# A change to a kernel

A Trainium2 kernel in raw Bass. Each change is traced through the code before it is run; then its result is given, and at the end why.

## The inputs

From the reference program:

~~~python
D_MODEL = 1024
BATCH = 1
SEQ = 256
DEPTH = 1
POOL_WINDOWS = (2, 4, 8, 16)
N_POOL_GROUPS = len(POOL_WINDOWS)
POOL_GROUP_DIM = D_MODEL // 8
POOL_WIDTH = N_POOL_GROUPS * POOL_GROUP_DIM
SSD_WIDTH = D_MODEL
SSD_HEAD_DIM = 64
SSD_HEADS = SSD_WIDTH // SSD_HEAD_DIM
SSD_GROUPS = 2
HEADS_PER_GROUP = SSD_HEADS // SSD_GROUPS
SSD_STATE = 128
SSD_CONV = 4
SSD_CHUNK = 128
CONV_DIM = SSD_WIDTH + 2 * SSD_GROUPS * SSD_STATE
MIX_WIDTH = POOL_WIDTH + SSD_WIDTH
IN_PROJ_DIM = POOL_WIDTH + SSD_WIDTH + CONV_DIM + SSD_HEADS
PEER_HEADS = 8
PEER_TOPK = 16
N_KEYS = 128
N_EXPERTS = N_KEYS * N_KEYS
D_KEY = 256
PEER_BLOCK = 128
N_MOD = 6
EPS = 1e-6
CHUNK = 64
LRU_WIDTH = D_MODEL
LRU_HEADS = 8
LRU_HEAD_DIM = LRU_WIDTH // LRU_HEADS
LRU_CONV = 4
LRU_C = 8.0
CONV_WIDTH = D_MODEL
CONV_GROUPS = 8
CONV_K = 3
N_BRANCHES = 2
IN_COLS = 2 * LRU_WIDTH + 3 * CONV_WIDTH + N_BRANCHES * D_MODEL
PEER_NKEYS = 128
PEER_N = PEER_NKEYS * PEER_NKEYS
PEER_DKEY = 256
def setup_inputs(seed=0):
    out = dict(first_inputs(seed))
    for name, value in second_inputs(seed + 1).items():
        if name != "x":
            out[name + "_2"] = value
    return out
def setup_inputs(seed=0):
    import zlib
    import numpy as np
    out = dict(_drawn_inputs(seed))
    spreads = {}
    factors = {'norm_mix': 2.856,
     'norm_ffn': 3.074,
     'pool_b': 3.633,
     'conv_b': 3.037,
     'ssd_norm': 3.465,
     'conv_a_b_2': 2.71,
     'b_a_2': 41.267,
     'b_x_2': 28.609,
     'final_g_2': 23.828,
     'd_skip': 19.202}
    for name, (base, spread) in spreads.items():
        noise = np.random.default_rng([zlib.crc32(name.encode()), seed]).standard_normal(out[name].shape)
        drawn = base * np.exp(spread * noise) if base else spread * noise
        out[name] = __import__('jax').numpy.asarray(drawn.astype(out[name].dtype))
    for name, factor in factors.items():
        out[name] = (out[name] * factor).astype(out[name].dtype)
    return out
~~~

## The kernel

This version passes the check below. Parts that the changes do not touch are left out, as marked.

~~~python
import numpy as np
import concourse.bass as bass
from concourse import mybir
from contextlib import ExitStack
P = 128
D = 1024
KC = D // P
T = 256
TT = T // P
POOL_W = (2, 4, 8, 16)
NPOOL = len(POOL_W)
UPAD = max(POOL_W)
SSD_TILES = 8
XBC_TILES = 12
HEADS = 16
HPG = 8
HD = 64
CH = 128
NCH = T // CH
TAPS = 4
# ... lines 21 to 26 left out
RING = 3
BLK = KC * P
# ... lines 29 to 33 left out
COL = {}
_at = 0
for _n, _w in _COLS:
    COL[_n] = (_at, _w)
    _at += _w
NCOL = _at
CIDENT, CONES, CMASK, CIOTA = 0, P, 2 * P, 3 * P
NCONST = 4 * P
def decoder_kernel(nc, A, out):
# ... lines 43 to 50 left out
    with ctx:
# ... lines 52 to 54 left out
        def S(name):
            if name not in sems:
                sems[name] = ctx.enter_context(nc.semaphore(name))
            return sems[name]
# ... lines 59 to 61 left out
        HC = KC // 2
        def normed(eng, tag, halves=2):
            eng.wait_ge(S("norm_done"), 2 * NORMED.index(tag) + halves)
        def split_ready(eng, tag, halves=2):
            eng.wait_ge(S("h_split"), 2 * SPLITS.index(tag) + halves)
        xT = sb("xT", [P, KC, T])
        h_hi = sb("h_hi", [P, KC, T], fp32r)
        h_lo = sb("h_lo", [P, KC, T], fp32r)
        prm = sb("prm", [P, NCOL])
        cst = sb("cst", [P, NCONST])
        ring = sb("ring", [P, RING, BLK])
# ... lines 73 to 80 left out
        mod = sb("mod", [P, 48])
        cact = sb("cact", [P, 8])
        epsc = sb("epsc", [P, 1])
        lru_s = sb("lru_s", [P, 8, 8])
        PS = [ctx.enter_context(nc.psum_tensor(f"ps{i}", [P, 512], fp32)) for i in range(8)]
        ident = cst[:, CIDENT:CIDENT + P]
# ... lines 87 to 89 left out
        def col(name, i, n=1):
            a = COL[name][0] + i
            return prm[:, a:a + n]
        def region(at, *shape):
            n = int(np.prod(shape))
            v = arena[:, at:at + n]
            if len(shape) == 2:
                return v.rearrange("p (a b) -> p a b", b=shape[1])
# ... lines 98 to 113 stand in the diff
        cbt = region(3328, 2, NCH * P)
        stT = region(3840, D)
        mixT = region(4864, NPOOL + SSD_TILES, T)
        tok = region(7936, 5, HEADS)
        seg = region(8192, 2, T)
        dec = region(8704, 2, T)
        mdec = region(9216, 2, T)
        ecs = region(9728, 2, P)
        cexp = region(9984, 2, P)
# ... lines 123 to 129 stand in the diff
        NC2 = TOPK * TOPK
        cand = region(12288, TT, PH, NC2)
        cand2 = region(16384, TT, PH, NC2)
        vv = region(20480, TT, LISTS, TOPK)
# ... lines 134 to 154 left out
        vb = region(12320, KC, T)
        cbv = region(14368, KC, TAPS_B - 1 + T)
        bb = region(20800, KC, T)
        gg = region(22848, KC, T)
# ... lines 159 to 164 stand in the diff
        first = {}
        def mark(label):
# ... lines 167 to 175 stand in the diff
        for m in range(KC):
            add("w_out", A["w_out"][m][:, 0:BLK])
            add("w_out", A["w_out"][m][:, BLK:BLK + 4 * P], 4 * P)
        PAIRS = NKEYS // 2
        TURNS = (PAIRS - AHEAD) // 2
        def peer_blocks(l):
            mark(f"wq{l}")
# ... lines 183 to 218 left out
        for _, _, _, who in blocks:
# ... lines 220 to 224 left out
        def slot(n):
            return n % RING
# ... lines 227 to 233 left out
        def wait_slot(eng, n):
            m = n - RING
            if m >= 0:
                if blocks[m][3]:
                    wait_parts(eng, m)
                else:
                    eng.wait_ge(S("block_used"), m + 1)
        def make_high(act, m, at=None):
            act.wait_ge(S(f"block_in{slot(m)}"), more_in(at) + 16 * (m // RING + 1))
            if at:
                act.wait_ge(S("block_used"), more(at) + (m - RING + 1))
            elif last_split(m) is not None:
                act.wait_ge(S("block_used"), last_split(m) + 1)
            nc.scalar.activation(ring_hi[:, part_slot(m), :], ring[:, slot(m), :],
                                 ACT.Copy).then_inc(S("high"), 1)
        def make_low(eng, ns, n, at=None):
            eng.wait_ge(S("high"), more(at) + (split_no[n] + 1))
            ns.tensor_tensor(ring_lo[:, part_slot(n), :], ring[:, slot(n), :],
                             ring_hi[:, part_slot(n), :].bitcast(fp32), ALU.subtract)\
                .then_inc(S(f"low_{blocks[n][3]}"), 1)
        def full(eng, n):
            eng.wait_ge(S(f"block_in{slot(n)}"), 16 * (n // RING + 1))
# ... lines 256 to 265 stand in the diff
            def experts(l):
                def table_load(name, i2, m, at=None):
                    if at:
                        sp.wait_ge(S(f"low_{blocks[m - RING][3]}"), more(at) + (low_no[m - RING] + 1))
                        src = A[f"{name}{l}"][ds(i2, 1), :, :].rearrange("a p n -> (a p) n")
                    else:
                        wait_slot(sp, m)
                        src = A[f"{name}{l}"][i2]
                    sp.dma_start(ring[:, slot(m), :], src).then_inc(S(f"block_in{slot(m)}"), 16)
# ... lines 275 to 282 left out
                def z_load(p, at=None):
                    if p >= 3:
                        sp.wait_ge(S(f"wf_ready{l}"), more_pairs(at) + (p - 2))
                    src = A[f"z{l}"][ds(more_pairs(at) + p, 1), :, :].rearrange("a p n -> (a p) n") if at \
                        else A[f"z{l}"][p]
                    sp.dma_start(z_back[p % 3], src).then_inc(S(f"z_in{l}_{p % 3}"), 16)
# ... lines 289 to 292 left out
                sp.wait_ge(S(f"g_ps{l}"), T // 4)
                for k in range(2):
                    sp.wait_ge(S(f"z_out{l}_{k}"), 16 * AHEAD_TOP // 2)
# ... lines 296 to 300 left out
                with sp.Fori(0, 5) as q:
                    for p in range(3, 9):
                        up_loads(p, (q, 12))
                        if p == 8:
                            for k in range(2):
                                sp.wait_ge(S(f"z_out{l}_{k}"), 16 * AHEAD // 2)
# ... lines 307 to 322 left out
                sp.wait_ge(S(f"wf_ready{l}"), AHEAD)
                sp.dma_start(xT[:, :, :], A["x_spill"]).then_inc(S(f"x_back{l}"), 16)
            n = 0
            while n < len(blocks):
                label, src, width, _ = blocks[n]
                if label == "exp":
                    l = 0 if n == first["exp0"] else 1
                    experts(l)
# ... lines 331 to 336 stand in the diff
            sp.wait_ge(S("out_done"), 16)
        @block.tensor
        def _(pe):
            mm = nc.tensor.matmul
            def norm_sum(tag, bank=4):
                for c in range(KC):
                    if c % HC == 0:
                        pe.wait_ge(S("sq_ready"), 2 * NORMS.index(tag) + c // HC + 1)
                    last = mm(PS[bank][:, 0:T], ones, sq[:, c, :], start=(c == 0), stop=(c == KC - 1))
# ... lines 346 to 353 stand in the diff
                last.then_inc(S("ada_ps"), 1)
            def product(psum, stat, move, start, stop):
                (s_hi, s_lo), (m_hi, m_lo) = stat, move
                mm(psum, s_lo, m_hi, start=start, stop=False)
                mm(psum, s_hi, m_lo, start=False, stop=False)
                return mm(psum, s_hi, m_hi, start=False, stop=stop)
            def parts(n, a, b):
                return ring_hi[:, part_slot(n), a:b], ring_lo[:, part_slot(n), a:b]
            def split_linear(n, psum, at=None, tag=None):
                wait_parts(pe, n, at)
                for c in range(KC):
                    if tag and c % HC == 0:
                        split_ready(pe, tag, c // HC + 1)
                    last = product(psum, parts(n, c * P, (c + 1) * P), (h_hi[:, c, :], h_lo[:, c, :]),
                                   c == 0, c == KC - 1)
                last.then_inc(S("block_used"), 1)
            def linear(n, psum, src, width=P, chunks=KC):
                full(pe, n)
                for c in range(chunks):
                    last = mm(psum, ring[:, slot(n), c * width:(c + 1) * width], src[:, c, :],
# ... lines 374 to 426 stand in the diff
                pe.wait_ge(S("mdec_ready"), h + 1)
                pe.wait_ge(S("cexp_ready"), h + 1)
                if j >= 2 and h % 2 == 0:
                    pe.wait_ge(S("y_evac"), j - 1)
                o = (h % 2) * HD
                dst = PS[2 + j % 2]
                mm(dst[o:o + HD, 0:CH], xdt[:, 0, h * HD:(h + 1) * HD], mdec[:, h % 2, 0:CH],
                   start=True, stop=True)
                mm(dst[o:o + HD, CH:2 * CH], xdt[:, 1, h * HD:(h + 1) * HD], mdec[:, h % 2, CH:2 * CH],
# ... lines 436 to 471 stand in the diff
                    split_linear(first[f"wq{l}"] + j, PS[j % 4][:, 0:T], tag=f"ffn{l}" if j == 0 else None)
                pe.wait_ge(S(f"q_evac{l}"), LISTS)
                for half in range(2):
                    n = first[f"keys{l}"] + half
# ... lines 476 to 483 left out
                    last.then_inc(S("block_used"), 1)
# ... lines 485 to 518 left out
                def up(m, p, at=None, start=False, stop=False):
                    pe.wait_ge(S(f"w_ready{l}"), more_pairs(at) + (p + 1))
                    for k in range(2):
# ... lines 522 to 529 left out
                        last.then_inc(S("block_used"), 1)
# ... lines 531 to 569 left out
            for s in range(SECT * KC):
                if s >= 7:
                    pe.wait_ge(S("in2_evac"), s - 6)
                if s == 3 * KC:
                    n = first["gates2"]
                    pe.wait_ge(S("xc_ready"), 1)
                    for j in range(KC):
# ... lines 577 to 584 left out
                        last.then_inc(S("block_used" if j % 4 == 3 else "gate_ps"), 1)
# ... lines 586 to 595 left out
        def _(act):
            A_ = nc.scalar.activation
            def norm_act(tag, src, sem, val, bank=4):
                act.wait_ge(S(sem), val)
                for f in range(2):
                    A_(sq[:, f * HC:(f + 1) * HC, :], src[:, f * HC:(f + 1) * HC, :], ACT.Square)\
                        .then_inc(S("sq_ready"), 1)
                act.wait_ge(S("sumsq"), NORMS.index(tag) + 1)
                A_(rstd, PS[bank][:, 0:T], ACT.Sqrt, bias=epsc[:, 0:1], scale=1.0 / D).then_inc(S("rms"), 1)
# ... lines 605 to 609 left out
            def highs(n, count, evac):
                for j in range(min(RING, count)):
                    make_high(act, n + j)
                for j in range(count):
                    if j + RING < count:
                        make_high(act, n + j + RING)
                    evac(j)
            act.wait_ge(S("prm_in"), 16)
            A_(cact[:, :], col("c", 0, 8), ACT.Silu).then_inc(S("cact_ready"), 1)
            act.wait_ge(S("eps_ready"), 1)
# ... lines 620 to 656 stand in the diff
            act.wait_ge(S("tok_ready"), 1)
            for h in range(HEADS):
                act.wait_ge(S("seg_ready"), h + 1)
# ... lines 660 to 671 stand in the diff
                split_h(f"ffn{l}", hT[:, :, :])
                def evac_q(j):
                    act.wait_ge(S("block_used"), first[f"wq{l}"] + j + 1)
                    A_(qT[:, j, :], PS[j % 4][:, 0:T], ACT.Copy).then_inc(S(f"q_evac{l}"), 1)
                highs(first[f"wq{l}"], LISTS, evac_q)
                for half in range(2):
                    act.wait_ge(S("block_used"), first[f"keys{l}"] + half + 1)
# ... lines 679 to 685 left out
                def ahead_pair(p, at=None, gate_turn=None):
# ... lines 687 to 691 left out
                    act.wait_ge(S("block_used"), more(at) + (m + 2))
                    if p >= 2:
                        act.wait_ge(S(f"z_out{l}_{p % 2}"), 8 * more_pairs(at) + 16 * (p // 2))
                    A_(wf[:, p % 2, :], PS[4 + p % 2][:, :], gelu).then_inc(S(f"act_done{l}"), 1)
# ... lines 696 to 698 left out
                    act.dma_start(dst, wf[:, p % 2, :]).then_inc(S(f"z_out{l}_{p % 2}"), 16)
# ... lines 700 to 713 left out
                for tt in range(TT):
                    act.wait_ge(S(f"gate_sub{l}"), tt + 1)
                    A_(tv[:, tt, :, :], tv[:, tt, :, :], ACT.Exp).then_inc(S(f"gate_exp{l}"), 1)
# ... lines 717 to 721 left out
                def weights_high(p, at=None, used=None):
                    act.wait_ge(S(f"wf_ready{l}"), more_pairs(at) + (p + 1))
                    if used is not None:
                        act.wait_ge(S("block_used"), more(at) + used)
                    A_(w_hi[:, p % 2, :], wf[:, p % 2, :], ACT.Copy).then_inc(S(f"w_high{l}"), 1)
# ... lines 727 to 739 left out
                def apply_gelu(m, p, at=None):
                    act.wait_ge(S("block_used"), more(at) + (m + 2))
                    A_(PS[4 + p % 2][:, :], PS[4 + p % 2][:, :], gelu).then_inc(S(f"act_done{l}"), 1)
# ... lines 743 to 768 left out
                act.wait_ge(S("block_used"), turn_block(l, TURNS - 1) + 6)
# ... lines 770 to 777 left out
            A_(lru_s[:, 1, :], col("lam", 0, 8), ACT.Abs).then_inc(S("lam_abs"), 1)
            act.wait_ge(S("lam_abs"), 1)
            A_(lru_s[:, 1, :], lru_s[:, 1, :], ACT.Exp, scale=-1.0).then_inc(S("lam_exp"), 1)
            act.wait_ge(S("lam_1pe"), 1)
            A_(lru_s[:, 3, :], lru_s[:, 2, :], ACT.Ln).then_inc(S("lam_ln"), 1)
# ... lines 783 to 787 left out
            for s in range(SECT * KC):
                sec, j = s // KC, s % KC
                if s == 3 * KC:
                    for k in range(KC):
                        if k % 4 == 3:
                            act.wait_ge(S("block_used"), first["gates2"] + k // 4 + 1)
# ... lines 794 to 802 left out
                act.wait_ge(S("block_used"), w_in2_block(s) + 1)
# ... lines 804 to 816 left out
                if s == 5 * KC:
                    act.wait_ge(S("mult_sq"), 1)
                    A_(th[:, :, :], th[:, :, :], ACT.Sqrt).then_inc(S("mult_ready"), 1)
                A_(dst, src, fn).then_inc(S("in2_evac"), 1)
# ... lines 821 to 825 left out
        def _(dve):
            v = nc.vector
            counts = {}
            def link(ins, signal="dve_chain", by=1):
                counts[signal] = counts.get(signal, 0) + by
                ins.then_inc(S(signal), by)
                dve.wait_ge(S(signal), counts[signal])
            TTn, TS, STT = v.tensor_tensor, v.tensor_scalar, v.scalar_tensor_tensor
            def norm_dve(tag, src, dst, scale, shift=None):
                dve.wait_ge(S("rms"), NORMS.index(tag) + 1)
                link(v.reciprocal(rstd, rstd))
                for f in range(2):
                    half = range(f * HC, (f + 1) * HC)
                    for c in half:
                        last = STT(dst[:, c, :], src[:, c, :], scale(c), rstd, ALU.mult, ALU.mult)
                    if shift is not None:
                        link(last)
                        for c in half:
                            last = TS(dst[:, c, :], dst[:, c, :], shift(c), None, ALU.add)
                    link(last, "norm_done")
            def split_low(tag, src):
                for f in range(2):
                    half = slice(f * HC, (f + 1) * HC)
                    dve.wait_ge(S("h_high"), 2 * SPLITS.index(tag) + f + 1)
# ... lines 850 to 868 stand in the diff
            v.memset(u_pad[:, :, 0:UPAD], 0.0)
            link(v.memset(xbc_in[:, :, 0:TAPS - 1], 0.0), "pads_ready")
# ... lines 871 to 893 stand in the diff
            def log1p(e, u, ln, tmp):
                link(TS(u, u, -1.0, None, ALU.add))
                link(TS(tmp, u, 0.0, None, ALU.is_equal))
                link(TTn(u, u, tmp, ALU.add))
                link(v.reciprocal(u, u))
                link(TTn(u, u, ln, ALU.mult))
                link(TTn(u, u, tmp, ALU.add))
                link(TTn(ln, u, e, ALU.mult))
            H16 = slice(0, HEADS)
            softplus_u(dts[H16, 1, :], dts[H16, 2, :], "dt_exp", "dt_1pe")
            dve.wait_ge(S("dt_ln"), 1)
            log1p(dts[H16, 1, :], dts[H16, 2, :], dts[H16, 3, :], dts[H16, 4, :])
            link(STT(dts[H16, 2, :], dts[H16, 0, :], 0.0, dts[H16, 3, :], ALU.max, ALU.add))
            dve.wait_ge(S("alog_exp"), 1)
            link(TS(dts[H16, 3, :], dts[H16, 2, :], lru_s[H16, 0, 0:1], -1.0, ALU.mult, ALU.mult))
            for c in range(NCH):
# ... lines 910 to 937 stand in the diff
                STT(mixT[:, NPOOL + j, :], xbc[:, j, :], col("d_skip", j), PS[2 + j % 2][:, 0:T],
                    ALU.mult, ALU.add).then_inc(S("y_evac"), 1)
            seg_head(0)
            for h in range(HEADS):
                if h + 1 < HEADS:
                    seg_head(h + 1)
                g = h // HPG
                dve.wait_ge(S("ecs_ready"), h + 1)
                if h >= 2:
                    dve.wait_ge(S("y_ps"), h - 1)
                TTn(cexp[:, h % 2, :], xbc[:, 10 + g, CH:2 * CH], ecs[:, h % 2, :], ALU.mult)\
                    .then_inc(S("cexp_ready"), 1)
                dve.wait_ge(S("dec_ready"), h + 1)
                TTn(mdec[:, h % 2, :], dec[:, h % 2, :], cbt[:, g, :], ALU.mult).then_inc(S("mdec_ready"), 1)
                if h % 2 == 1 and h >= 3:
                    y_pair(h // 2 - 1)
            y_pair(HEADS // 2 - 1)
            dve.wait_ge(S("y_evac"), HEADS // 2)
# ... lines 956 to 966 stand in the diff
            dve.wait_ge(S("w_out_evac"), KC)
            def top16(src, src2, vals, idx, rows, finish):
                for r in rows:
# ... lines 970 to 978 left out
                link(last)
                for r in rows:
                    last = v.max_index(idx(r)[:, 8:16], vals(r)[:, 8:16], src2(r))
# ... lines 982 to 987 stand in the diff
                dve.wait_ge(S(f"sc_ready{l}"), 2)
                for tt in range(TT):
                    top16(lambda r: sc[:, tt, r, :], lambda r: sc2[:, tt, r, :], lambda r: vv[:, tt, r, :],
                          lambda r: ii[:, tt, r, :], range(LISTS), "dve_chain")
                    link(v.tensor_copy(iif[:, tt, :, :], ii[:, tt, :, :]))
                    v4 = vv[:, tt, :, :].rearrange("p (h s) k -> p h s k", s=2)
                    for h in range(PH):
                        last = TTn(cand[:, tt, h, :].rearrange("p (a b) -> p a b", a=TOPK),
# ... lines 996 to 1057 left out
                def weigh_back(p, at=None):
                    in_loop = 32 * at[0] if at else 0
                    dve.wait_ge(S(f"z_in{l}_{p % 3}"), in_loop + 16 * (p // 3 + 1))
# ... lines 1061 to 1069 left out
                for k in range(2):
                    dve.wait_ge(S(f"z_out{l}_{k}"), 16 * AHEAD // 2)
# ... lines 1072 to 1182 left out
            for m in range(KC):
                if m + RING < KC:
                    make_low(dve, v, first["w_out2"] + m + RING)
                dve.wait_ge(S("block_used"), first["w_out2"] + m + 1)
                TTn(xT[:, m, :], PS[m % 4][:, 0:T], xT[:, m, :], ALU.add).then_inc(S("w_out2_evac"), 1)
            dve.wait_ge(S("w_out2_evac"), KC)
            peer(1, lambda c: col("norm2", c), None)
# ... lines 1190 to 1202 stand in the diff
            n = 0
            def link(ins):
                nonlocal n
                n += 1
                ins.then_inc(S("pool_chain"), 1)
                pool.wait_ge(S("pool_chain"), n)
# ... lines 1209 to 1221 left out
            def peer(l):
                normed(pool, f"ffn{l}")
                pool.dma_start(A["x_spill"], xT[:, :, :]).then_inc(S(f"x_out{l}"), 16)
# ... lines 1225 to 1240 left out
def kernel(**inputs):
    import concourse.bacc as bacc
    from concourse.bass_utils import run_bass_kernel_spmd
    I = {k: np.asarray(v) for k, v in inputs.items()}
    f = np.float32
    prm = {
# ... lines 1247 to 1263 left out
    inv = np.zeros((P, NPOOL, T), f)
    for g, w in enumerate(POOL_W):
        inv[:, g] = 1.0 / np.minimum(np.arange(T) + 1, w)
    w_in = I["w_in"][0]
# ... lines 1268 to 1295 left out
    feed, A = {}, {}
    for name, a in arrays.items():
        a = np.ascontiguousarray(a)
        feed[f"in_{name}"] = a
        A[name] = nc.dram_tensor(f"in_{name}", a.shape, mybir.dt.from_np(a.dtype), kind="ExternalInput").ap()
    out = nc.dram_tensor("out", (P, KC, T), mybir.dt.float32, kind="ExternalOutput").ap()
    for name, shape in (("z0", (NKEYS // 2, P, 512)), ("z1", (NKEYS // 2, P, 512)), ("x_spill", (P, KC, T))):
        A[name] = nc.dram_tensor(f"kept_{name}", shape, mybir.dt.float32, kind="Internal").ap()
# ... lines 1304 to 1307 left out
~~~

## The check

Each version is built for the chip and then run in the instruction-level simulator with its race detector on. The run must end, and the outputs must be finite and agree with the reference within bounds. A version can fail by a data race, a semaphore race, a deadlock, NaN or inf, wrong values, a read of memory that it has not written, or a refusal by the build. The simulator fills memory that was never written with NaN and refuses most reads of bytes that still belong to an earlier tile. The race detector takes semaphore waits and drains, with what follows from them, as order. Queue order serves between TensorE's matmuls and transposes, except in the row-tile case below; on another engine it does not order a compute instruction's write after an earlier compute instruction's read, whatever the distance. It also counts as data races, when nothing orders them, two engines on one PSUM bank and 32-partition quadrant, reads included; two matmuls from different row tiles of one tiling mode into one bank and quadrant; and two Pool instructions in which different Q7 cores both read or both write the same 16 partitions, the cores being counted from each operand's start partition. A wait on an engine's compute instruction covers its earlier compute instructions. Most reads of SBUF or PSUM bytes last written under another tensor's name are refused, padding included.

## Change 1, to the kernel above

~~~diff
--- before.py
+++ after.py
@@ -98,16 +98,18 @@
             if len(shape) == 3:
                 return v.rearrange("p (a b c) -> p a b c", b=shape[1], c=shape[2])
             return v
-        ada_buf = region(0, 2, KC * D)
+        ada_buf = [region(0, KC, D), region(8192, KC, D)]
+        ada_buf_late = [region(8192, KC, D), region(20480, KC, D)]
         ada_acc = region(16384, 2, D)
         sq = region(18432, KC, T)
-        rstd = region(20480, T)
-        u_pad = region(20736, NPOOL, UPAD + T)
-        zs = region(21824, KC, T)
-        xbc_in = region(23872, XBC_TILES, TAPS - 1 + T)
-        hT = region(26980, KC, T)
-        inv = region(29028, NPOOL, T)
-        dts = region(30052, 6, T)
+        xbc = region(18432, XBC_TILES, T)
+        u_pad = region(21504, NPOOL, UPAD + T)
+        zs = region(22592, KC, T)
+        xbc_in = region(24640, XBC_TILES, TAPS - 1 + T)
+        hT = region(27748, KC, T)
+        inv = region(29796, NPOOL, T)
+        dts = region(30820, 6, T)
+        rstd = region(32356, T)
         xdt = region(0, NCH, D)
         xdte = region(2048, D)
         btok = region(3072, 2, P)
@@ -123,7 +125,6 @@
         p_sum = region(10240, 2, UPAD + T)
         p_mix = region(10784, NPOOL, T)
         p_t = region(11808, NPOOL, T)
-        xbc = region(12832, XBC_TILES, T)
         qT = region(0, LISTS, T)
         sc = region(4096, TT, LISTS, NKEYS)
         sc2 = region(8192, TT, LISTS, NKEYS)
@@ -159,6 +160,7 @@
         av = region(24896, KC, T)
         th = region(16440, KC, T)
         hs = region(29100, KC, T)
+        ROW_BANKS = (0, 1, 6, 7)
         blocks = []
         def add(label, src, width=BLK, split=None):
             blocks.append((label, src, width, split))
@@ -167,9 +169,13 @@
             first[label] = len(blocks)
         AHEAD, AHEAD_TOP = 34, 18
         mark("w_in")
-        for j in range(24):
+        for j in [*range(12, 24), *range(0, 12)]:
+            if j == 0:
+                mark("w_dt")
+                add("w_in", A["w_dt"], KC * HEADS)
             add("w_in", A["w_in"][j], split="pool")
-        add("w_in", A["w_dt"], KC * HEADS)
+        def w_in_block(i):
+            return first["w_in"] + i + (i >= XBC_TILES)
         mark("pool_w")
         add("pool_w", A["pool_w"], NPOOL * P)
         mark("w_out")
@@ -256,10 +262,18 @@
         block = ctx.enter_context(nc.Block())
         @block.sync
         def _(sp):
+            ADA_Q = 4
+            def ada_load(s, k):
+                buf = (ada_buf if s < 4 else ada_buf_late)[s % 2]
+                w = KC * D // ADA_Q
+                sp.dma_start(buf.rearrange("p c n -> p (c n)")[:, k * w:(k + 1) * w],
+                             A["w_ada"][s][:, k * w:(k + 1) * w]).then_inc(S(f"ada_in{s % 2}_{k}"), 16)
             sp.dma_start(prm[:, :], A["prm"]).then_inc(S("prm_in"), 16)
             sp.dma_start(cst[:, :], A["cst"]).then_inc(S("cst_in"), 16)
             sp.dma_start(xT[:, :, :], A["xT"]).then_inc(S("x_in"), 16)
-            sp.dma_start(inv[:, :, :], A["inv"]).then_inc(S("inv_in"), 16)
+            for s in range(2):
+                for k in range(ADA_Q):
+                    ada_load(s, k)
             def load(n, src, width):
                 wait_slot(sp, n)
                 sp.dma_start(ring[:, slot(n), 0:width], src).then_inc(S(f"block_in{slot(n)}"), 16)
@@ -331,6 +345,19 @@
                     n += 4 * PAIRS
                 else:
                     load(n, src, width)
+                    i = n - first["w_in"] - RING
+                    if i == 0:
+                        sp.dma_start(inv[:, :, :], A["inv"]).then_inc(S("inv_in"), 16)
+                    if 0 <= i < 16 and i % 2 == 0:
+                        if i % 8 == 0:
+                            sp.wait_ge(S("ada_acc"), i // 8 + 1)
+                        ada_load(2 + i // 8, i // 2 % 4)
+                    if label == "w_out" and (n - first["w_out"]) % 2 == 1:
+                        i = (n - first["w_out"]) // 2
+                        if i == 0:
+                            sp.wait_ge(S("y_gated"), 1)
+                            sp.wait_ge(S("pool_out"), 1)
+                        ada_load(4 + i // 4, i % 4)
                     n += 1
             normed(sp, "fin")
             sp.dma_start(out, hT[:, :, :]).then_inc(S("out_done"), 16)
@@ -346,8 +373,6 @@
                 last.then_inc(S("sumsq"), 1)
             def ada(s):
                 pe.wait_ge(S("ada_acc"), s + 1)
-                if s == 2:
-                    pe.wait_ge(S("ada_bias"), 2)
                 for j in range(KC):
                     last = mm(PS[7][:, s * KC + j:s * KC + j + 1], ada_acc[:, s % 2, j * P:(j + 1) * P],
                               ones[:, 0:1], start=True, stop=True)
@@ -374,53 +399,66 @@
                               start=(c == 0), stop=(c == chunks - 1))
                 last.then_inc(S("block_used"), 1)
             pe.wait_ge(S("cst_in"), 16)
+            norm_sum("mix")
             ada(0)
             ada(1)
-            norm_sum("mix")
-            for j in range(24):
-                if j >= 4:
-                    pe.wait_ge(S("w_in_evac"), j - 3)
-                split_linear(first["w_in"] + j, PS[j % 4][:, 0:T], tag="mix" if j == 0 else None)
-            pe.wait_ge(S("w_in_evac"), 21)
-            linear(first["w_in"] + 24, PS[0][0:HEADS, 0:T], hT, width=HEADS)
-            for s in range(2, 6):
-                ada(s)
+            def in_product(i):
+                if i >= 3:
+                    pe.wait_ge(S("w_in_evac"), i - 2 + (i - 3 >= XBC_TILES))
+                split_linear(w_in_block(i), PS[i % 3][:, 0:T], tag="mix" if i == 0 else None)
+            for i in range(XBC_TILES):
+                in_product(i)
+                if i == 10:
+                    pe.wait_ge(S("mod_ready"), 2)
+                    ada(2)
+            linear(first["w_dt"], PS[5][0:HEADS, 0:T], hT, width=HEADS)
+            for i in range(XBC_TILES, XBC_TILES + 8):
+                in_product(i)
+                if i == 18:
+                    ada(3)
             pe.wait_ge(S("acs_ready"), 1)
             pe.wait_ge(S("dte_ready"), 1)
             for i, (row, c) in enumerate([(2, 0), (2, 1), (4, 0), (4, 1), (5, 0)]):
-                last = nc.tensor.transpose(PS[4][:, i * HEADS:(i + 1) * HEADS],
+                last = nc.tensor.transpose(PS[7][:, P + i * HEADS:P + (i + 1) * HEADS],
                                            dts[0:HEADS, row, c * CH:(c + 1) * CH], ident[0:HEADS, 0:HEADS])
             last.then_inc(S("tok_ps"), 1)
             pe.wait_ge(S("xbc_ready"), 1)
-            pe.wait_ge(S("w_in_evac"), 25)
+            for g in range(2):
+                last = nc.tensor.transpose(PS[7][:, (2 + g) * P:(3 + g) * P], xbc[:, 8 + g, 0:CH], ident)
+            last.then_inc(S("btok_ps"), 1)
             for b in range(4):
                 for k in range(4):
-                    last = nc.tensor.transpose(PS[b][:, k * P:(k + 1) * P],
+                    last = nc.tensor.transpose(PS[3 + b][:, k * P:(k + 1) * P],
                                                xbc[:, (b % 2) * 4 + k, (b // 2) * CH:(b // 2 + 1) * CH], ident)
                 last.then_inc(S("xtok_ps"), 1)
-            for g in range(2):
-                last = nc.tensor.transpose(PS[5][:, g * P:(g + 1) * P], xbc[:, 8 + g, 0:CH], ident)
-            last.then_inc(S("btok_ps"), 1)
+            in_product(20)
+            pe.wait_ge(S("xdt_ready"), 1)
             for g in range(2):
                 for c in range(NCH):
                     k = g * NCH + c
-                    last = mm(PS[6][:, k * P:(k + 1) * P], xbc[:, 8 + g, c * CH:(c + 1) * CH],
+                    last = mm(PS[3][:, k * P:(k + 1) * P], xbc[:, 8 + g, c * CH:(c + 1) * CH],
                               xbc[:, 10 + g, c * CH:(c + 1) * CH], start=True, stop=True)
             last.then_inc(S("cb_ps"), 1)
+            in_product(21)
             pe.wait_ge(S("btok_ready"), 1)
             pe.wait_ge(S("xdte_ready"), 1)
-            pe.wait_ge(S("tok_ready"), 1)
             for g in range(2):
                 last = mm(PS[4 + g][:, :], btok[:, g, :], xdte[:, g * 512:(g + 1) * 512], start=True, stop=True)
             last.then_inc(S("st_ps"), 1)
+            in_product(22)
+            in_product(23)
             def head_rows(h):
-                if h >= 2:
-                    pe.wait_ge(S("ecs_ready"), h - 1)
-                mm(PS[h % 2][:, 0:T], ident[0:HEADS, h:h + 1].to_broadcast([HEADS, P]), dts[0:HEADS, 4, :],
-                   start=True, stop=True).then_inc(S("rows_ps"), 1)
+                if h >= len(ROW_BANKS):
+                    pe.wait_ge(S("ecs_ready"), h - len(ROW_BANKS) + 1)
+                mm(PS[ROW_BANKS[h % 4]][:, 0:T], ident[0:HEADS, h:h + 1].to_broadcast([HEADS, P]),
+                   dts[0:HEADS, 4, :], start=True, stop=True).then_inc(S("rows_ps"), 1)
             pe.wait_ge(S("xdt_ready"), 4)
-            head_rows(0)
-            head_rows(1)
+            pe.wait_ge(S("btok_ready"), 1)
+            pe.wait_ge(S("mod_ready"), 4)
+            pe.wait_ge(S("w_in_evac"), 25)
+            pe.wait_ge(S("cb_ready"), 1)
+            for h in range(4):
+                head_rows(h)
             pe.wait_ge(S("st_ready"), 1)
             for h in range(HEADS):
                 g, j = h // HPG, h // 2
@@ -436,36 +474,42 @@
                    start=True, stop=False)
                 mm(dst[o:o + HD, CH:2 * CH], stT[:, h * HD:(h + 1) * HD], cexp[:, h % 2, :],
                    start=False, stop=True).then_inc(S("y_ps"), 1)
-                if h + 2 < HEADS:
-                    head_rows(h + 2)
+                if h + 4 < HEADS:
+                    head_rows(h + 4)
             n = first["pool_w"]
             full(pe, n)
             pe.wait_ge(S("pmix_ready"), 1)
             pe.wait_ge(S("st_ready"), 1)
             for g in range(NPOOL):
-                last = mm(PS[6 + g // 2][:, (g % 2) * T:(g % 2 + 1) * T], ring[:, slot(n), g * P:(g + 1) * P],
+                last = mm(PS[4 + g // 2][:, (g % 2) * T:(g % 2 + 1) * T], ring[:, slot(n), g * P:(g + 1) * P],
                           p_mix[:, g, :], start=True, stop=True)
             last.then_inc(S("block_used"), 1)
-            norm_sum("ssd")
-            normed(pe, "ssd")
+            norm_sum("ssd", bank=6)
             pe.wait_ge(S("pool_out"), 1)
-            pe.wait_ge(S("y_evac"), 8)
             for m in range(KC):
                 n = first["w_out"] + 2 * m
                 if m >= 4:
                     pe.wait_ge(S("w_out_evac"), m - 3)
                 full(pe, n)
                 for c in range(KC):
+                    if m == 0 and c == NPOOL:
+                        normed(pe, "ssd", 1)
                     last = mm(PS[m % 4][:, 0:T], ring[:, slot(n), c * P:(c + 1) * P], mixT[:, c, :],
                               start=(c == 0), stop=False)
                 last.then_inc(S("block_used"), 1)
                 full(pe, n + 1)
+                if m == 0:
+                    normed(pe, "ssd")
                 for c in range(4):
                     last = mm(PS[m % 4][:, 0:T], ring[:, slot(n + 1), c * P:(c + 1) * P], mixT[:, KC + c, :],
                               start=False, stop=(c == 3))
                 last.then_inc(S("block_used"), 1)
+                if m == 5:
+                    ada(4)
             def peer(l):
                 norm_sum(f"ffn{l}")
+                if l == 0:
+                    ada(5)
                 for j in range(LISTS):
                     if j >= 4:
                         pe.wait_ge(S(f"q_evac{l}"), j - 3)
@@ -620,37 +664,50 @@
             norm_act("mix", xT[:, :, :], "x_in", 16)
             act.wait_ge(S("pads_ready"), 1)
             split_h("mix", hT[:, :, :])
-            def evac_in(j):
-                act.wait_ge(S("block_used"), first["w_in"] + j + 1)
-                src = PS[j % 4][:, 0:T]
-                if j < 4:
-                    A_(u_pad[:, j, UPAD:], src, ACT.Copy).then_inc(S("w_in_evac"), 1)
-                elif j < 12:
-                    A_(zs[:, j - 4, :], src, ACT.Silu).then_inc(S("w_in_evac"), 1)
+            def evac_in(i):
+                act.wait_ge(S("block_used"), w_in_block(i) + 1)
+                src = PS[i % 3][:, 0:T]
+                if i < 12:
+                    A_(xbc_in[:, i, TAPS - 1:], src, ACT.Copy).then_inc(S("w_in_evac"), 1)
+                elif i < 16:
+                    A_(u_pad[:, i - 12, UPAD:], src, ACT.Copy).then_inc(S("w_in_evac"), 1)
                 else:
-                    A_(xbc_in[:, j - 12, TAPS - 1:], src, ACT.Copy).then_inc(S("w_in_evac"), 1)
-            highs(first["w_in"], 24, evac_in)
-            act.wait_ge(S("block_used"), first["w_in"] + 25)
-            A_(dts[0:HEADS, 0, :], PS[0][0:HEADS, 0:T], ACT.Identity,
-               bias=prm[0:HEADS, COL["dt_bias"][0]:COL["dt_bias"][0] + 1]).then_inc(S("w_in_evac"), 1)
-            act.wait_ge(S("w_in_evac"), 25)
-            A_(dts[0:HEADS, 1, :], dts[0:HEADS, 0, :], ACT.Abs).then_inc(S("dt_abs"), 1)
-            act.wait_ge(S("dt_abs"), 1)
-            A_(dts[0:HEADS, 1, :], dts[0:HEADS, 1, :], ACT.Exp, scale=-1.0).then_inc(S("dt_exp"), 1)
-            A_(lru_s[0:HEADS, 0, 0:1], prm[0:HEADS, COL["a_log"][0]:COL["a_log"][0] + 1], ACT.Exp)\
-                .then_inc(S("alog_exp"), 1)
-            act.wait_ge(S("dt_1pe"), 1)
-            A_(dts[0:HEADS, 3, :], dts[0:HEADS, 2, :], ACT.Ln).then_inc(S("dt_ln"), 1)
-            act.wait_ge(S("acs_ready"), 1)
-            A_(dts[0:HEADS, 5, 0:CH], dts[0:HEADS, 4, 0:CH], ACT.Exp, scale=-1.0,
-               bias=dts[0:HEADS, 4, CH - 1:CH]).then_inc(S("dte_ready"), 1)
-            act.wait_ge(S("conv_ready"), 1)
-            A_(xbc[:, :, :], xbc[:, :, :], ACT.Silu).then_inc(S("xbc_ready"), 1)
-            act.wait_ge(S("btok_ps"), 1)
-            A_(btok[:, :, :], PS[5][:, 0:2 * P].rearrange("p (g n) -> p g n", g=2), ACT.Copy)\
-                .then_inc(S("btok_ready"), 1)
-            act.wait_ge(S("cb_ps"), 1)
-            A_(cbt[:, :, :], PS[6][:, :].rearrange("p (g n) -> p g n", g=2), ACT.Copy).then_inc(S("cb_ready"), 1)
+                    A_(zs[:, i - 16, :], src, ACT.Silu).then_inc(S("w_in_evac"), 1)
+                if i == 11:
+                    act.wait_ge(S("block_used"), first["w_dt"] + 1)
+                    A_(dts[0:HEADS, 0, :], PS[5][0:HEADS, 0:T], ACT.Identity,
+                       bias=prm[0:HEADS, COL["dt_bias"][0]:COL["dt_bias"][0] + 1]).then_inc(S("w_in_evac"), 1)
+                    act.wait_ge(S("w_in_evac"), 13)
+                    A_(dts[0:HEADS, 1, :], dts[0:HEADS, 0, :], ACT.Abs).then_inc(S("dt_abs"), 1)
+                    act.wait_ge(S("dt_abs"), 1)
+                    A_(dts[0:HEADS, 1, :], dts[0:HEADS, 1, :], ACT.Exp, scale=-1.0).then_inc(S("dt_exp"), 1)
+                    A_(lru_s[0:HEADS, 0, 0:1], prm[0:HEADS, COL["a_log"][0]:COL["a_log"][0] + 1], ACT.Exp)\
+                        .then_inc(S("alog_exp"), 1)
+                if i == 14:
+                    act.wait_ge(S("dt_1pe"), 1)
+                    A_(dts[0:HEADS, 3, :], dts[0:HEADS, 2, :], ACT.Ln).then_inc(S("dt_ln"), 1)
+                if i == 16:
+                    act.wait_ge(S("conv_ready"), 1)
+                    A_(xbc[:, :, :], xbc[:, :, :], ACT.Silu).then_inc(S("xbc_ready"), 1)
+                if i == 17:
+                    act.wait_ge(S("acs_ready"), 1)
+                    A_(dts[0:HEADS, 5, 0:CH], dts[0:HEADS, 4, 0:CH], ACT.Exp, scale=-1.0,
+                       bias=dts[0:HEADS, 4, CH - 1:CH]).then_inc(S("dte_ready"), 1)
+                if i == 20:
+                    act.wait_ge(S("btok_ps"), 1)
+                    act.wait_ge(S("tok_ready"), 1)
+                    A_(btok[:, :, :], PS[7][:, 2 * P:4 * P].rearrange("p (g n) -> p g n", g=2), ACT.Copy)\
+                        .then_inc(S("btok_ready"), 1)
+            for i in range(RING):
+                make_high(act, w_in_block(i))
+            for i in range(24):
+                if i + RING < 24:
+                    make_high(act, w_in_block(i + RING))
+                evac_in(i)
+                if i == 21:
+                    act.wait_ge(S("cb_ps"), 1)
+                    A_(cbt[:, :, :], PS[3][:, :].rearrange("p (g n) -> p g n", g=2), ACT.Copy)\
+                        .then_inc(S("cb_ready"), 1)
             act.wait_ge(S("st_ps"), 1)
             A_(stT[:, 0:512], PS[4][:, :], ACT.Copy)
             A_(stT[:, 512:1024], PS[5][:, :], ACT.Copy).then_inc(S("st_ready"), 1)
@@ -660,12 +717,12 @@
                 if h >= 2:
                     act.wait_ge(S("cexp_ready"), h - 1)
                     act.wait_ge(S("mdec_ready"), h - 1)
-                A_(ecs[:, h % 2, :], PS[h % 2][:, CH:2 * CH], ACT.Exp).then_inc(S("ecs_ready"), 1)
+                A_(ecs[:, h % 2, :], PS[ROW_BANKS[h % 4]][:, CH:2 * CH], ACT.Exp).then_inc(S("ecs_ready"), 1)
                 for c in range(NCH):
                     last = A_(dec[:, h % 2, c * CH:(c + 1) * CH], seg[:, h % 2, c * CH:(c + 1) * CH], ACT.Exp,
                               bias=tok[:, 2 + c, h:h + 1])
                 last.then_inc(S("dec_ready"), 1)
-            norm_act("ssd", mixT[:, NPOOL:, :], "y_gated", 1)
+            norm_act("ssd", mixT[:, NPOOL:, :], "y_gated", 1, bank=6)
             def peer(l, x_sem, x_val):
                 gelu = ACT.Gelu if l == 0 else ACT.Gelu_apprx_tanh
                 norm_act(f"ffn{l}", xT[:, :, :], x_sem, x_val)
@@ -850,19 +907,24 @@
                     link(TTn(h_lo[:, half, :], src[:, half, :], h_hi[:, half, :].bitcast(fp32), ALU.subtract),
                          "h_split")
             def ada(s):
-                dve.wait_ge(S(f"ada_in{s % 2}"), 16 * (s // 2 + 1))
-                if s >= 2:
+                for k in range(4):
+                    ada_piece(s, k)
+            def ada_piece(s, k):
+                if k == 0 and s >= 2:
                     dve.wait_ge(S("ada_ps"), s - 1)
-                w = ada_buf[:, s % 2, :].rearrange("p (c n) -> p c n", c=KC)
+                dve.wait_ge(S(f"ada_in{s % 2}_{k}"), 16 * (s // 2 + 1))
+                w = (ada_buf if s < 4 else ada_buf_late)[s % 2]
                 acc = ada_acc[:, s % 2, :]
-                link(TS(acc, w[:, 0, :], cact[:, 0:1], None, ALU.mult))
-                for c in range(1, KC):
-                    link(STT(acc, w[:, c, :], cact[:, c:c + 1], acc, ALU.mult, ALU.add),
-                         "ada_acc" if c == KC - 1 else "dve_chain")
+                for c in (2 * k, 2 * k + 1):
+                    if c == 0:
+                        link(TS(acc, w[:, 0, :], cact[:, 0:1], None, ALU.mult))
+                    else:
+                        link(STT(acc, w[:, c, :], cact[:, c:c + 1], acc, ALU.mult, ALU.add),
+                             "ada_acc" if c == KC - 1 else "dve_chain")
             def ada_out(s):
-                dve.wait_ge(S("ada_ps"), 2 if s < 2 else 6)
+                dve.wait_ge(S("ada_ps"), {0: 2, 2: 4}.get(s, s + 1))
                 m = mod[:, s * KC:(s + 1) * KC]
-                link(TTn(m, PS[7][:, s * KC:(s + 1) * KC], col("b_ada", s * KC, KC), ALU.add), "ada_bias")
+                link(TTn(m, PS[7][:, s * KC:(s + 1) * KC], col("b_ada", s * KC, KC), ALU.add), "mod_ready")
                 if s in (1, 4):
                     link(STT(m, m, 1.0, col("norm_mix" if s == 1 else "norm_ffn", 0, KC), ALU.add, ALU.mult))
             link(v.memset(epsc[:, :], EPS), "eps_ready")
@@ -871,23 +933,32 @@
             dve.wait_ge(S("prm_in"), 16)
             dve.wait_ge(S("cact_ready"), 1)
             ada(0)
+            dve.wait_ge(S("rms"), 1)
+            link(v.reciprocal(rstd, rstd))
+            link(TTn(hT[:, :, :], xT[:, :, :], rstd[:, None, :].to_broadcast([P, KC, T]), ALU.mult))
             ada(1)
             ada_out(0)
             ada_out(1)
-            norm_dve("mix", xT[:, :, :], hT[:, :, :], lambda c: mod[:, KC + c:KC + c + 1], lambda c: mod[:, c:c + 1])
+            for f in range(2):
+                for c in range(f * HC, (f + 1) * HC):
+                    last = TS(hT[:, c, :], hT[:, c, :], mod[:, KC + c:KC + c + 1], mod[:, c:c + 1],
+                              ALU.mult, ALU.add)
+                link(last, "norm_done")
             split_low("mix", hT[:, :, :])
-            for s in range(2, 6):
-                ada(s)
-            link(v.memset(p_sum[:, :, 0:UPAD], 0.0), "ada_free")
-            dve.wait_ge(S("w_in_evac"), 24)
-            for j in range(XBC_TILES):
-                last = TS(xbc[:, j, :], xbc_in[:, j, 0:T], col("conv_w", j), col("conv_b", j), ALU.mult, ALU.add)
-            link(last)
-            for k in range(1, TAPS):
-                for j in range(XBC_TILES):
-                    last = STT(xbc[:, j, :], xbc_in[:, j, k:k + T], col("conv_w", k * XBC_TILES + j), xbc[:, j, :],
-                               ALU.mult, ALU.add)
-                link(last, "conv_ready" if k == TAPS - 1 else "dve_chain")
+            def conv_tile(j):
+                link(TS(xbc[:, j, :], xbc_in[:, j, 0:T], col("conv_w", j), col("conv_b", j), ALU.mult, ALU.add))
+                for k in range(1, TAPS):
+                    link(STT(xbc[:, j, :], xbc_in[:, j, k:k + T], col("conv_w", k * XBC_TILES + j), xbc[:, j, :],
+                             ALU.mult, ALU.add), "conv_ready" if (j, k) == (XBC_TILES - 1, TAPS - 1) else "dve_chain")
+            for k in range(4):
+                ada_piece(2, k)
+                if k:
+                    for j in (2 * k - 2, 2 * k - 1):
+                        dve.wait_ge(S("w_in_evac"), j + 1)
+                        conv_tile(j)
+            for j in range(6, XBC_TILES):
+                dve.wait_ge(S("w_in_evac"), j + 1)
+                conv_tile(j)
             def softplus_u(e, u, sem_in, sem_out):
                 dve.wait_ge(S(sem_in), 1)
                 link(TS(u, e, 1.0, None, ALU.add), sem_out)
@@ -910,28 +981,32 @@
                 last = v.tensor_tensor_scan(dts[H16, 4, c * CH:(c + 1) * CH], cst[H16, CONES:CONES + CH],
                                             dts[H16, 3, c * CH:(c + 1) * CH], 0.0, ALU.mult, ALU.add)
             link(last, "acs_ready")
+            ada(3)
+            link(v.memset(p_sum[:, :, 0:UPAD], 0.0), "ada_free")
             dve.wait_ge(S("tok_ps"), 1)
-            v.tensor_copy(tok[:, 0:2, :], PS[4][:, 0:2 * HEADS].rearrange("p (a h) -> p a h", a=2))
-            TS(tok[:, 2:4, :], PS[4][:, 2 * HEADS:4 * HEADS].rearrange("p (a h) -> p a h", a=2), -1.0, None, ALU.mult)
-            link(v.tensor_copy(tok[:, 4, :], PS[4][:, 4 * HEADS:5 * HEADS]), "tok_ready")
+            tok_ps = PS[7][:, P:P + 5 * HEADS]
+            v.tensor_copy(tok[:, 0:2, :], tok_ps[:, 0:2 * HEADS].rearrange("p (a h) -> p a h", a=2))
+            TS(tok[:, 2:4, :], tok_ps[:, 2 * HEADS:4 * HEADS].rearrange("p (a h) -> p a h", a=2), -1.0, None, ALU.mult)
+            link(v.tensor_copy(tok[:, 4, :], tok_ps[:, 4 * HEADS:5 * HEADS]), "tok_ready")
             for b in range(4):
                 c, hf = b // 2, b % 2
                 dve.wait_ge(S("xtok_ps"), b + 1)
                 last = TTn(xdt[:, c, hf * 512:(hf + 1) * 512].rearrange("p (h d) -> p h d", d=HD),
-                           PS[b][:, :].rearrange("p (h d) -> p h d", d=HD),
+                           PS[3 + b][:, :].rearrange("p (h d) -> p h d", d=HD),
                            tok[:, c, hf * HPG:(hf + 1) * HPG][:, :, None].to_broadcast([P, HPG, HD]), ALU.mult)
                 link(last, "xdt_ready")
             link(TTn(xdte.rearrange("p (h d) -> p h d", d=HD), xdt[:, 0, :].rearrange("p (h d) -> p h d", d=HD),
                      tok[:, 4, :][:, :, None].to_broadcast([P, HEADS, HD]), ALU.mult), "xdte_ready")
+            dve.wait_ge(S("btok_ready"), 1)
+            ada_out(2)
+            ada_out(3)
             dve.wait_ge(S("cb_ready"), 1)
-            for s in range(2, 6):
-                ada_out(s)
             def seg_head(h):
                 dve.wait_ge(S("rows_ps"), h + 1)
                 if h >= 2:
                     dve.wait_ge(S("dec_ready"), h - 1)
                 TTn(seg[:, h % 2, :].rearrange("p (c l) -> p c l", c=NCH),
-                    PS[h % 2][:, 0:T].rearrange("p (c l) -> p c l", c=NCH),
+                    PS[ROW_BANKS[h % 4]][:, 0:T].rearrange("p (c l) -> p c l", c=NCH),
                     mask[:, None, :].to_broadcast([P, NCH, CH]), ALU.add).then_inc(S("seg_ready"), 1)
             def y_pair(j):
                 dve.wait_ge(S("y_ps"), 2 * j + 2)
@@ -956,11 +1031,14 @@
             link(TTn(mixT[:, NPOOL:, :], mixT[:, NPOOL:, :], zs[:, :, :], ALU.mult), "y_gated")
             dve.wait_ge(S("block_used"), first["pool_w"] + 1)
             for g in range(NPOOL):
-                last = TS(mixT[:, g, :], PS[6 + g // 2][:, (g % 2) * T:(g % 2 + 1) * T], col("pool_b", g),
+                last = TS(mixT[:, g, :], PS[4 + g // 2][:, (g % 2) * T:(g % 2 + 1) * T], col("pool_b", g),
                           col("pool_scale", g), ALU.add, ALU.mult)
             last.then_inc(S("pool_out"), 1)
             norm_dve("ssd", mixT[:, NPOOL:, :], mixT[:, NPOOL:, :], lambda c: col("ssd_norm", c))
             for m in range(KC):
+                ada_piece(4 + m // 4, m % 4)
+                if m == 7:
+                    ada_out(4)
                 dve.wait_ge(S("block_used"), first["w_out"] + 2 * m + 2)
                 STT(xT[:, m, :], PS[m % 4][:, 0:T], mod[:, 2 * KC + m:2 * KC + m + 1], xT[:, m, :],
                     ALU.mult, ALU.add).then_inc(S("w_out_evac"), 1)
@@ -982,6 +1060,8 @@
                 link(last, finish)
             def peer(l, scale, shift):
                 norm_dve(f"ffn{l}", xT[:, :, :], hT[:, :, :], scale, shift)
+                if l == 0:
+                    ada_out(5)
                 split_low(f"ffn{l}", hT[:, :, :])
                 for j in range(LISTS):
                     make_low(dve, v, first[f"wq{l}"] + j)
@@ -1190,13 +1270,9 @@
             norm_dve("fin", xT[:, :, :], hT[:, :, :], lambda c: col("final", c))
         @block.gpsimd
         def _(pool):
-            for s in range(6):
-                if s >= 2:
-                    pool.wait_ge(S("ada_acc"), s - 1)
-                pool.dma_start(ada_buf[:, s % 2, :], A["w_ada"][s]).then_inc(S(f"ada_in{s % 2}"), 16)
-            for j in range(24):
-                make_low(pool, nc.gpsimd, first["w_in"] + j)
-            pool.wait_ge(S("w_in_evac"), 4)
+            for i in range(24):
+                make_low(pool, nc.gpsimd, w_in_block(i))
+            pool.wait_ge(S("w_in_evac"), 17)
             pool.wait_ge(S("ada_free"), 1)
             pool.wait_ge(S("inv_in"), 16)
             g_ = nc.gpsimd
~~~

### Trace

1. Hunks in order.
 - Regions: `ada_buf` becomes two views (floats 0–8191, 8192–16383). `ada_buf_late` is 8192–16383 and 20480–28671. `xbc` moves to 18432–21503, `u_pad` to 21504, `zs` to 22592, `xbc_in` to 24640, `hT` to 27748, `inv` to 29796, `dts` to 30820, `rstd` to 32356–32611. `ROW_BANKS` is (0,1,6,7).
 - Blocks: xbc columns first, then `w_dt` as block 12, then the rest. `w_in_block` maps the index.
 - SP: quarter loads `ada_load(s,k)` on `ada_in{s%2}_{k}`, placed among the ring loads; `inv` moves.
 - PE: `norm_sum` before `ada`. `in_product` uses PS 0–2, `w_dt` PS5, tok and btok transposes PS7, xtok PS3–6, cb PS3, head rows four deep, pool PS4–5, the ssd sum PS6, and ada(4), ada(5) come late.
 - ACT: `evac_in` is reindexed, with the dt, Silu and btok steps inside it.
 - DVE: `ada_piece`, `conv_tile`, `mod_ready`, tok read from PS7, late `ada_out`.
 - Pool: ada DMAs removed; lows in the new order; waits 17 and `ada_free`.

2. Space. The highest float was 30052+1536=31588 and is now 32612. The arena declaration is left out, so the bound cannot be tested. The regions sum without holes: 18432+3072=21504, +1088=22592, +2048=24640, +3108=27748, +2048=29796, +1024=30820, +1536=32356.

3. Does the `w_dt` block break the counts? `w_in_block(11)=11` and `w_in_block(12)=13`, so block 12 is free for `w_dt`. `in_product(14)` waits for 12 evacuations (0..11). `in_product(15)` waits for 13+1=14: twelve, the dt one, and evac 12. `in_product(23)` waits for 22, covering evac 20. The total is 24+1=25, matching `wait_ge(S("w_in_evac"), 25)`.

4. Can ACT and PE block each other at the dt block? At i=11 ACT first calls `make_high` for block 15. Its load waits through `wait_slot` for `block_used` 13, which is `linear(first["w_dt"])`. PE reaches that after `in_product(11)` (9 evacuations, present) and `ada(2)`. `ada(2)` needs `ada_acc` 3, which DVE gives after piece (2,3), before conv tiles 4 and 5. That needs evacuations up to 4 and the quarter issued at n=9, whose slot wait concerns block 6. No cycle.

5. Ada loads. For s=2, i=0,2,4,6 gives k=0..3 behind `ada_acc` 1. For s=3, i=8..14 is behind `ada_acc` 2, the last at n=17. DVE waits 32 on each quarter semaphore. One s is consumed before the next increments, so no wait can be met by a foreign increment. For s=4 the loads follow `y_gated` and `pool_out`, after ada(3), and the wait is 48. For s=5 the separate buffer covers `u_pad`, `zs`, `xbc_in` and parts of `xbc` and `hT`, whose printed readers finish before those two signals.

6. Does `xbc` over `sq` collide? DVE waits `rms` 1 before its conv tiles. ACT raises that after `sumsq`, which follows PE's reads of `sq`. The later `sq` writes by ACT wait `y_gated`, behind `y_evac` 8. Ordered.

7. PS7 before the transposes. ada(0) and ada(1) write columns 0–15, and DVE reads after `ada_ps` 2. ada(2) waits `mod_ready` 2, raised by the second bias add. ada(3) follows with no DVE read in between. Ordered.

8. PS7 at the transposes. PE passes `acs_ready` and `dte_ready`, writes `PS[7][:, P + i * HEADS:...]` (columns 128–207), and does `last.then_inc(S("tok_ps"), 1)`. It then does `pe.wait_ge(S("xbc_ready"), 1)` and writes `PS[7][:, (2 + g) * P:(3 + g) * P]` (columns 256–511, all 128 partitions). DVE waits `tok_ps` 1 and reads `tok_ps[:, 0:2 * HEADS]` and two more slices of PS7, then raises `tok_ready`. Does anything put the DVE reads before the btok writes?

9. `xbc_ready` comes from ACT at i=16, whereas `dte_ready` comes at i=17, so that wait is already met when PE arrives. No wait on `tok_ready` stands ahead of the btok transposes, and the old PE wait on it is removed. Old tok used PS4 and old btok PS5, so the sharing is new.

10. The other direction: does DVE read only after the btok writes? Before its reads it waits only `tok_ps`. The first `xtok_ps` wait comes after them. ACT's `wait_ge(S("tok_ready"), 1)` at i=20 orders ACT's read after DVE's, not PE's writes. DVE's reads and PE's writes are thus unordered on one bank and all four quadrants. The Trainium skill's PSUM page says disjoint columns do not help: a TensorE write beside a VectorE read in one bank and quadrant raises a collision.

11. Remaining banks. xtok into PS5 follows `dte_ready`, after ACT's dt read. cb into PS3 waits `xdt_ready` 1. State products wait `xdte_ready`. Head rows in 0, 1, 6, 7 wait `w_in_evac` 25, `xdt_ready` 4 and `mod_ready` 4; reuse waits `ecs_ready`, and the DVE read is covered by the `mdec_ready` chain behind `seg_ready`. Pool products into PS4–5 wait `st_ready`. These hold.

12. Late parts. ada(4) at m=5 needs DVE pieces at m=0..3, which need w_out odd loads 0..3; evacuations follow each piece, so PE is not starved. `ada_out(4)` waits 5. ada(5) follows the ffn0 sum, and `ada_out(5)` waits 6. No cycle.

13. Weighing. Nothing printed suggests a deadlock or wrong counts earlier; the arena size stays unseen. The unordered pair in PS7, btok transposes against DVE's tok reads, exists on every schedule and comes before any output. The forecast is a data race by PSUM bank conflict.

Verdict before the run: it fails with a data race (chance of passing: 5 in 100).

### Result

The version failed with a data race.

~~~text
PsumBankConflict: PSUM bank conflict (core 0): DVE READ(ps7) and the earlier PE WRITE(ps7) both use PSUM bank 7, partitions 0-31, and nothing orders them: the earlier instruction is PE instruction #535 and engine DVE is only synchronized with PE instructions through #533.
Prior Instruction I-2149 :  PE Matmult out=[dt.float32@ps7_set+384:[[512, 128], [1, 128]]] in=[dt.float32@cst_set:[[512, 128], [1, 128]], dt.float32@arena_set+20736:[[32768, 128], [1, 128]]] start_tensor_calc=True stop_tensor_calc=True is_transpose=True tile_size=(128, 128) tile_position=(0, 0)  update:S[btok_ps]++1
Current Instruction I-14494 : DVE TensorCopy wait:S[tok_ps]>=1 out=[dt.float32@arena_set+7936:[[32768, 128], [1, 32]]] in=[dt.float32@ps7_set+128:[[512, 128], [1, 32]]] 
~~~

## Trying a fix

Step 10 found this. The earlier instruction, PE #535, is the second btok transpose into `ps7_set+384`; the DVE `TensorCopy` reads `ps7_set+128` knowing PE only through #533, the `tok_ps` producer. PE needs `tok_ready` before the btok transposes.

~~~diff
--- before.py
+++ after.py
@@ -423,4 +423,5 @@
                                            dts[0:HEADS, row, c * CH:(c + 1) * CH], ident[0:HEADS, 0:HEADS])
             last.then_inc(S("tok_ps"), 1)
+            pe.wait_ge(S("tok_ready"), 1)
             pe.wait_ge(S("xbc_ready"), 1)
             for g in range(2):
~~~

`tok_ready` follows all three DVE reads of PS7, so both btok transposes come after them. DVE reaches it needing only `tok_ps` and `ada(3)`, whose data PE has already consumed, so no cycle appears. ACT's btok read and `ada_out(2)`, `ada_out(3)` stay ordered by `btok_ps` and `btok_ready`; no count or space changes. The remaining risk is a fault in the left-out lines or later stages that the first one hid. Chance of passing: 85 in 100.

The patched version passed the check.

The run confirms that the wait on `tok_ready` closes the PS7 conflict and brings no deadlock in the simulator; the patched version was not run on a chip. The patch cures the fault and keeps the shared bank. It gives up overlap: the `xtok` transposes into PS3 to PS6 now also follow DVE's `tok` copies. Issuing them before the wait, with the `btok` transposes after it, is another place to mend; that version was not run.

## Why change 1 failed

The deciding rule is the check's own: two engines on one PSUM bank and 32-partition quadrant need an order, reads included. Before the change the `tok` transposes went to PS4 and the `btok` transposes to PS5, so the two never met. The old PE wait on `tok_ready` stood only before the state products, which wrote PS4 again.

A chip can be harmed. The Trainium skill's PSUM page measures a TensorE write beside a VectorE read in one bank and quadrant as `PSUM_COLLISION` with wrong read data, at disjoint columns too. This kernel on a chip: not run.

The trace in hindsight. Steps 8 to 10 decided it, and they hold: `tok_ps` orders DVE after the `tok` transposes, but nothing ordered its reads against the `btok` writes.

The message settles step 2's open doubt. The arena row is 32768 floats, and `rstd` ends at 32356 + 256 = 32612, so it fits. Since the patched version differs by one wait and passes, the pass also supports, for the simulator only, the closures in steps 3 to 7, 11 and 12. Step 5's claim about finished readers rested partly on left-out lines.

To carry over. When a change moves two PE outputs into one PSUM bank and 32-partition quadrant, check that the reader of the first is ordered against PE's write of the second. A semaphore raised by the first output does not give that order, and disjoint columns do not replace it.
